# A change to a kernel

A Trainium2 kernel in raw Bass. Each change is traced through the code before it is run; then its result is given, and at the end why.

## The inputs

From the reference program:

~~~python
D_MODEL = 1024
BATCH = 1
SEQ = 1024
DEPTH = 2
SC_GROUPS = 8
SC_GROUP_DIM = 64
SC_WIDTH = SC_GROUPS * SC_GROUP_DIM
CONV_WIDTH = 3
ATT_HEADS = 8
HEAD_DIM = 64
IDX_HEADS = 4
IDX_DIM = 64
TOPK_MAX = 256
Q_BLOCK = 128
ROT_DIM = HEAD_DIM // 4
ROPE_THETA = 500000.0
IDX_SCALE = (IDX_HEADS * IDX_DIM) ** -0.5
ATT_SCALE = HEAD_DIM ** -0.5
SG_GROUPS = 8
SG_GROUP_DIM = 64
SG_WIDTH = SG_GROUPS * SG_GROUP_DIM
SG_CHUNK = 128
GLA_HEADS = 4
GLA_DK = 64
GLA_DV = 128
GLA_RANK = 16
GLA_CHUNK = 64
GATE_NORMALIZER = 16.0
D_FF = 2816
EPS = 1e-6
LN_EPS = 1e-5
N_EVEN = (DEPTH + 1) // 2
N_ODD = DEPTH // 2
EVEN_SIZES = (3 * SC_WIDTH, ATT_HEADS * HEAD_DIM, HEAD_DIM, HEAD_DIM, IDX_HEADS * IDX_DIM, IDX_DIM, IDX_HEADS)
EVEN_COLS = int(sum(EVEN_SIZES))
EVEN_SPLIT = tuple(int(c) for c in np.cumsum(EVEN_SIZES)[:-1])
EVEN_MIX = SC_WIDTH + ATT_HEADS * HEAD_DIM
ODD_COLS = int(sum(ODD_SIZES))
ODD_SPLIT = tuple(int(c) for c in np.cumsum(ODD_SIZES)[:-1])
def setup_inputs(seed: int = 0) -> dict:
    key = jax.random.key(seed)
    ks = iter(jax.random.split(key, 32))
    def nrm(shape, scale):
        return jax.random.normal(next(ks), shape, jnp.float32) * scale
    def gain(shape):
        return 1.0 + nrm(shape, 0.1)
    x = nrm((BATCH, SEQ, D_MODEL), 1.0)
    offsets = jax.random.randint(next(ks), (BATCH, 1), 0, 1024, dtype=jnp.int32)
    positions = jnp.arange(SEQ, dtype=jnp.int32)[None, :] + offsets
    return {
        'x': x,
        'positions': positions,
        'ev_norm': gain((N_EVEN, D_MODEL)),
        'ev_w_in': nrm((N_EVEN, D_MODEL, EVEN_COLS), D_MODEL ** -0.5),
        'sc_conv_w': nrm((N_EVEN, CONV_WIDTH, SC_WIDTH), CONV_WIDTH ** -0.5),
        'q_norm': gain((N_EVEN, HEAD_DIM)),
        'k_norm': gain((N_EVEN, HEAD_DIM)),
        'ev_w_out': nrm((N_EVEN, EVEN_MIX, D_MODEL), EVEN_MIX ** -0.5),
        'od_norm': gain((N_ODD, D_MODEL)),
        'od_w_in': nrm((N_ODD, D_MODEL, ODD_COLS), D_MODEL ** -0.5),
        'sg_ln_g': gain((N_ODD, SG_WIDTH)),
        'sg_ln_b': nrm((N_ODD, SG_WIDTH), 0.1),
        'sg_w': nrm((N_ODD, SG_GROUPS, SG_CHUNK, SG_CHUNK), SG_CHUNK ** -0.5),
        'sg_b': gain((N_ODD, SG_GROUPS, SG_CHUNK)),
        'gla_w_gate': nrm((N_ODD, GLA_RANK, GLA_HEADS * GLA_DK), GLA_RANK ** -0.5),
        'gla_b_gate': nrm((N_ODD, GLA_HEADS * GLA_DK), 0.1),
        'gla_o_norm': gain((N_ODD, GLA_DV)),
        'od_w_out': nrm((N_ODD, ODD_MIX, D_MODEL), ODD_MIX ** -0.5),
        'ffn_norm': gain((DEPTH, D_MODEL)),
        'ffn_w_up': nrm((DEPTH, D_MODEL, 2 * D_FF), D_MODEL ** -0.5),
        'ffn_conv_w': nrm((DEPTH, CONV_WIDTH, 2 * D_FF), CONV_WIDTH ** -0.5),
        'ffn_conv_b': nrm((DEPTH, 2 * D_FF), 0.01),
        'ffn_w_down': nrm((DEPTH, D_FF, D_MODEL), D_FF ** -0.5),
    }
def setup_inputs(seed=0):
    import zlib
    import numpy as np
    out = dict(_drawn_inputs(seed))
    spreads = {}
    factors = {'q_norm': 5.163, 'k_norm': 4.957, 'gla_b_gate': 4.522, 'ffn_conv_b': 6.054}
    for name, (base, spread) in spreads.items():
        noise = np.random.default_rng([zlib.crc32(name.encode()), seed]).standard_normal(out[name].shape)
        drawn = base * np.exp(spread * noise) if base else spread * noise
        out[name] = __import__('jax').numpy.asarray(drawn.astype(out[name].dtype))
    for name, factor in factors.items():
        out[name] = (out[name] * factor).astype(out[name].dtype)
    return out
~~~

## The kernel

This version passes the check below. Parts that the changes do not touch are left out, as marked.

~~~python
from contextlib import ExitStack
import concourse.bass as bass
from concourse import mybir
F32 = mybir.dt.float32
F16 = mybir.dt.float16
I32 = mybir.dt.int32
U8 = mybir.dt.uint8
ALU = mybir.AluOpType
ACT = mybir.ActivationFunctionType
AX_X = mybir.AxisListType.X
P = 128
D = 1024
T = 1024
KT = D // P
NB = T // P
HALF = 512
W_SCALE = 256.0
W_UNSCALE = 1.0 / W_SCALE
# ... lines 19 to 21 left out
HEADS, HD = 8, 64
# ... lines 23 to 40 left out
FT = D_FF // P
# ... lines 42 to 45 left out
BY_DVE = [4, 3]
ACT_GROUPS = [7, 2], [6, 5]
BY_ACT = ACT_GROUPS[1] + ACT_GROUPS[0]
SEARCH = BY_DVE + BY_ACT
# ... lines 50 to 52 left out
VECTOR_MIX_BITS = [at + MIX_EVERY * i for at in (MIX_PROD, MIX_NEAR_TAP, MIX_FAR_TAP, MIX_SECOND, MIX_LOW) for i in range(4)]
SHARED = 2
LOW_AT_BIT = {2: 1, 3: 4, 4: 6, 5: 9, 6: 12, 7: 14, 8: 17, 9: 20, 10: 22, 11: 25}
SEARCH_BEGIN_STEPS = 12
SHARED_BY_DVE = [bit for bit in range(SEARCH_BITS) if bit not in VECTOR_MIX_BITS]
# ... lines 58 to 63 stand in the diff
VEC_AT = {}
_n = 0
for _k, _v in VEC_ROWS.items():
    VEC_AT[_k] = _n
    _n += _v
NVEC = _n
POOL_NORMS = (1, 3)
def build(nc, t, out):
    ctx = ExitStack()
    with ctx:
# ... lines 74 to 80 left out
        xT = sb("xT", [P, KT, T])
# ... lines 82 to 85 left out
        work = sb("work", [P, 4, T])
# ... lines 87 to 97 left out
        arena_all = sb("arena", [P, A_FRONT + A_WORDS])
        arena = arena_all[:, A_FRONT:]
        def view(at, shape, dt=F32):
# ... lines 101 to 110 left out
            elif len(shape) == 3:
# ... lines 112 to 147 left out
        score = [view(8736 + score_at[b], [P * (b + 1)]) for b in range(NB)]
# ... lines 149 to 160 left out
        (S_V, S_CAND, S_COUNT, S_NEG, S_TAKE, S_NEGI, S_NEAR, S_TRY, S_BACK) = range(9)
        srch = sb("srch", [P, 9, 8])
        srch_i = srch[:].bitcast(I32)
# ... lines 164 to 166 left out
        for _c, _b in enumerate(SEARCH):
            _at = sum(P * (x + 1) for x in SEARCH[:_c])
# ... lines 169 to 173 left out
        last_signs = [sign_row[:, _at:_at + P * (SEARCH[0] + 1)], att[:, 1, 256:512].bitcast(F16)] + signs
# ... lines 175 to 235 left out
        w_parts, w_split, unit_done = sem("w_parts"), sem("w_split"), sem("unit_done")
# ... lines 237 to 239 left out
        tok_rms, tok_rstd, tok_normed = rms_ready, rstd_ready, rstd_spread
        hf_ready, hhi_ready, h_ready, h_ready_pool = sem("hf_ready"), sem("hhi_ready"), sem("h_ready"), sem("h_ready_pool")
        tm_done, tm_copied, tm_step, rms9_ready = sem("tm_done"), sem("tm_copied"), sem("tm_step"), sem("rms9_ready")
        tm_roped, tm_high, tm_low = sem("tm_roped"), sem("tm_high"), sem("tm_low")
        tm_turned, tm_evict_act, tm_evict_dve = sem("tm_turned"), sem("tm_evict_act"), sem("tm_evict_dve")
# ... lines 245 to 250 stand in the diff
        top_step, mask_ready = sem("top_step"), sem("mask_ready")
        cand_ready, act_counted = sem("cand_ready"), sem("act_counted")
        s_done, masked_max, exp_done = sem("s_done"), sem("masked_max"), sem("exp_done")
        p_turned, p_hi, p_lo = sem("p_turned"), sem("p_hi"), sem("p_lo")
        pv_done, o_ready = sem("pv_done"), sem("o_ready")
# ... lines 256 to 294 left out
        unit0, ring0 = {}, {}
        nu = nr = 0
        order = [("ev_tm", 8, 0), ("ev_sc", 12, 12), ("ev_out_a", 8, 8), ("ev_out", 8, 10), ("up0", 2, 2), ("plain0", 0, 4),
# ... lines 298 to 301 left out
        for name, count, ring in order:
            unit0[name], ring0[name] = nu, nr
# ... lines 304 to 308 left out
        def woven(kind, i):
            return unit0["down0c_and_tm"] + WOVEN.index((kind, i))
# ... lines 311 to 322 left out
        for _g, (_f0, _nf) in enumerate(GROUPS):
# ... lines 324 to 333 left out
        def group_of(f):
            return max(g for g, (f0, _) in enumerate(GROUPS) if f >= f0)
# ... lines 336 to 444 left out
        def early_pair(m):
            return pair(m % 3 if m < EARLY_ALONE else 0)
# ... lines 447 to 467 left out
        def _(sp):
# ... lines 469 to 510 left out
            def ffn_stream(layer):
# ... lines 512 to 521 left out
                sp.wait_ge(unit_done, ring0[("ev_out", "od_out")[layer]] + 1)
# ... lines 523 to 525 left out
                sp.wait_ge(w_split, unit0[f"up{layer}"] + 2)
# ... lines 527 to 574 left out
        def _(pool):
# ... lines 576 to 588 left out
            G = nc.gpsimd
# ... lines 590 to 626 left out
            def split(n, slot, src, scaled, hi, lo, ring=None, hi_by_act=False, low_at=None):
# ... lines 628 to 630 left out
                if ring is not None:
                    pool.wait_ge(unit_done, ring - 1)
# ... lines 633 to 640 left out
            def split_ring(n, u, words, ring, low_at=None):
                s = u % 2
                split(n, s, stage[:, s, 0:words], w_scaled[:, 0:words], w_hi[:, s, 0:words], w_lo[:, s, 0:words], ring, low_at=low_at)
# ... lines 644 to 671 left out
            def su_first(layer, p):
# ... lines 673 to 677 left out
                if p == 0:
                    pool.wait_ge(w_split, unit0[f"up{layer}"] + 2)
# ... lines 680 to 682 left out
                G.tensor_tensor(sums_a[:, 0, :], up[:, 0, :], up[:, 1, :], ALU.add).then_inc(su_sum, 1)
# ... lines 684 to 720 left out
            def split_woven(down_words):
                for n, (kind, i) in enumerate(WOVEN, unit0["down0c_and_tm"]):
# ... lines 723 to 739 left out
                    else:
# ... lines 741 to 743 left out
                        ring = None if late else ring0["down0c"] + (i if kind == "down" else 6 + i)
                        split(n, s, stage[:, s, 0:words], w_scaled[:, 0:words], hi, lo, ring)
            def ffn_split(layer):
# ... lines 747 to 772 left out
                for m in range(KT):
                    split_ring(unit0["down1c"] + m, m, nf * P, ring0["down1c"] + m)
            for i, k in enumerate(TW_BY_POOL):
# ... lines 776 to 795 left out
                nc.gpsimd.tensor_scalar(mix_hi[:, i, :], work[:, 1, :], 1.0, 1.0, ALU.mult, ALU.mult).then_inc(a_hi, 1)
            for u in range(12):
                split_ring(unit0["ev_sc"] + u, u, 1024, ring0["ev_sc"] + u if u >= 2 else None, LOW_AT_BIT.get(u))
                if u >= 3 and u % 3 == 0:
                    mixer_tap(u // 3 - 1)
                if u >= 3 and u % 3 == 1:
# ... lines 802 to 810 stand in the diff
                pool.wait_ge(ranked, b - 1)
                nc.gpsimd.tensor_scalar(s, s, value, -PENALTY, ALU.is_le, ALU.mult).then_inc(pick_step, 1)
                pool.wait_ge(pick_step, 2 * (b - 2) + 1)
                nc.gpsimd.tensor_tensor(s, s, capped[:, 0:L], ALU.add).then_inc(pick_step, 1)
                pool.wait_ge(pick_step, 2 * (b - 2) + 2)
                nc.gpsimd.tensor_tensor(s[:, 1:L], s[:, 1:L], capped[:, 0:L - 1], ALU.subtract).then_inc(picked, 1)
            split_section("ev_out", 2, 3, words=lambda u: (KT - EARLY_KS) * P)
            split_tail("ev_out", 6, (KT - EARLY_KS) * P)
# ... lines 819 to 824 left out
            pool.wait_ge(w_split, unit0["od_r_b"] + 2)
# ... lines 826 to 833 left out
            for j in range(6):
                n, s = unit0["od_out_a"] + j, j % 2
# ... lines 836 to 838 left out
                if j == 2:
# ... lines 840 to 843 left out
                    pool.wait_ge(unit_done, ring0["od_out_a"])
# ... lines 845 to 852 left out
        def _(pe):
# ... lines 854 to 913 left out
            def first_two_units(n):
                for hf in range(2):
                    for k in range(KT):
                        wait_tile(n, hf, k)
                        for slot in range(2):
# ... lines 919 to 923 left out
                            if hf == 1 and k == KT - 1:
                                last.then_inc(unit_done, 1)
# ... lines 926 to 942 left out
            def tail_units(base, nk, weights, hi, lo, k0, pairs, split_at, between):
                for hf in range(2):
                    for mi in range(2):
# ... lines 946 to 948 left out
                        for k in range(nk):
# ... lines 950 to 953 left out
                            if k == nk - 1:
                                last.then_inc(unit_done, 1)
# ... lines 956 to 968 left out
            def ffn(layer):
                c0 = 2 * FT * layer + 4
                pe.wait_ge(conv_done, c0)
                pe.wait_ge(w_split, unit0[f"up{layer}"] + 2)
# ... lines 973 to 982 left out
                def plain(p):
                    q, s = su_of(layer, p), bank_set(tile_of(p))
                    hi, lo = set_hi[q % 2][4], set_lo[q % 2][4]
                    for g in range(2):
# ... lines 987 to 1000 left out
                        last.then_inc(unit_done, 1)
                plain(FIRST)
                plain(SECOND)
                def down():
# ... lines 1005 to 1007 left out
                    def part(m, k0, k1):
# ... lines 1009 to 1016 left out
                        if k1 == nf:
                            last.then_inc(unit_done, 1)
# ... lines 1019 to 1023 left out
                    pe.wait_ge(w_split, unit0["down0c_and_tm"] + 1 if step == 2 else ready)
                    part(0, 0, nf - 1)
                    pe.wait_ge(w_split, unit0["down0c_and_tm"] + 2 if step == 2 else ready + 1)
# ... lines 1027 to 1029 left out
                    with pe.Fori(0, 2) as i:
                        for mi in range(2):
                            pe.wait_ge(x_added, i * 2 + (at + 3 + mi))
                            pe.wait_ge(w_split, i * (2 * step) + (ready + (2 + mi) * step))
                            three_pass(mi, nf, hid_hi, hid_lo, 0, pair(p0 + mi), True, True).then_inc(unit_done, 1)
# ... lines 1035 to 1094 left out
            def odd():
# ... lines 1096 to 1121 left out
                for u in range(2):
                    pe.wait_ge(otm_copied, NB - 1 + u)
                    pe.wait_ge(w_split, unit0["od_r_b"] + u + 1)
                    three_pass(u, 8, h_hi, h_lo, 0, pair(u), True, True).then_inc(unit_done, 1)
# ... lines 1126 to 1134 left out
                def project_u(i):
# ... lines 1136 to 1139 left out
                    pe.wait_ge(w_split, unit0["od_u"] + i + 1)
                    three_pass(i % 2, 8, h_hi, h_lo, 0, pair(i % 2), True, True).then_inc(unit_done, 1)
# ... lines 1142 to 1182 left out
                def project_kq(i):
# ... lines 1184 to 1190 left out
                    pe.wait_ge(w_split, unit0["od_kq"] + i + 1)
# ... lines 1192 to 1199 left out
                    last.then_inc(unit_done, 1)
# ... lines 1201 to 1214 left out
                def half_unit(piece):
                    j, part = divmod(piece, 2)
                    dst = pair(1 + 2 * (j % 2))
                    if part == 0:
# ... lines 1219 to 1223 left out
                        pe.wait_ge(w_split, unit0["od_out_a"] + j + 1)
# ... lines 1225 to 1230 left out
                    if part == 1:
                        last.then_inc(unit_done, 1)
# ... lines 1233 to 1269 left out
                def out_part(m, k0, k1):
# ... lines 1271 to 1279 left out
                    if k1 == KT:
                        last.then_inc(unit_done, 1)
# ... lines 1282 to 1289 left out
                pe.wait_ge(w_split, unit0["od_out"] + 1)
# ... lines 1291 to 1295 left out
                pe.wait_ge(w_split, unit0["od_out"] + 2)
# ... lines 1297 to 1300 left out
                with pe.Fori(0, 2) as i:
                    for mi in range(2):
                        pe.wait_ge(x_added, i * 2 + (2 + OD_AT + 1 + mi))
                        pe.wait_ge(w_split, i * 2 + (unit0["od_out"] + 3 + mi))
                        three_pass(mi, 4, mix_hi, mix_lo, 4, pair(HEAD_PAIR[mi]), True, True).then_inc(unit_done, 1)
                tail_units(OD_AT, 4, (tail_hi, tail_lo), mix_hi, mix_lo, 4, HEAD_PAIR,
                           [unit0["od_out_b"] + 5 + mi for mi in range(2)],
# ... lines 1308 to 1397 left out
            for n in range(12):
                pe.wait_ge((a_cg, a_prod, a_f)[n % 3], 1)
                if n >= 4:
                    i0, g0 = divmod(n - 4, 3)
                    pe.wait_ge((a_cg, a_prod, a_f)[g0], i0 + (2, 2, 3)[g0])
                pe.wait_ge(w_split, unit0["ev_sc"] + n + 1)
# ... lines 1404 to 1411 stand in the diff
                    for hf in range(2):
                        last = mm(early_pair(m)[:, hf * HALF:(hf + 1) * HALF], w, a[:, k, hf * HALF:(hf + 1) * HALF],
                                  start=(k == 0 and pss == 0), stop=(k == EARLY_KS - 1 and pss == 2))
                if k == EARLY_KS - 1:
                    last.then_inc(unit_done, 1)
            def early_unit(m):
                if m == 0:
                    pe.wait_ge(a_f, 5)
                elif m == 1:
                    pe.wait_ge(a_cg, 5)
                elif m == 2:
                    pe.wait_ge(a_prod, 5)
                else:
                    pe.wait_ge(early_added, EARLY0 + m - 2)
                pe.wait_ge(w_split, unit0["ev_out_a"] + m + 1)
                three_pass(m % 2, EARLY_KS, mix_hi, mix_lo, 0, early_pair(m), True, True).then_inc(unit_done, 1)
            def scores(n):
                b, h = divmod(n, HEADS)
                L = P * (b + 1)
# ... lines 1431 to 1437 stand in the diff
                        last = mm(dst[:, c:min(L, c + HALF)], q_st[:, h, b * P:(b + 1) * P],
# ... lines 1439 to 1444 stand in the diff
                    pe.wait_ge(exp_done, HEADS * b + h + 1)
                for tile in head_tiles[b, h]:
                    _, _, bank, s0, s1 = tiles[tile]
                    if tile >= 3:
                        pe.wait_ge(p_lo, tile - 2)
# ... lines 1450 to 1453 left out
            def weigh(n):
# ... lines 1455 to 1458 left out
                for s in range(b + 1):
                    for pss, (p_, v_) in enumerate(((pT_hi, v_hi), (pT_hi, v_lo), (pT_lo, v_hi))):
                        last = mm(ps[:, 6, h * HD:(h + 1) * HD], p_[:, h % 2, s * P:(s + 1) * P], v_[:, s, :],
                                  start=(s == 0 and pss == 0), stop=(s == b and pss == 2))
                last.then_inc(pv_done, 1)
            for m in range(EARLY_ALONE):
                early_unit(m)
# ... lines 1466 to 1472 stand in the diff
                b, h = divmod(n, HEADS)
                if n in EARLY_PIECES:
                    early_piece(*EARLY_PIECES[n])
                if n + 2 < HEADS * NB:
                    scores(n + 2)
# ... lines 1478 to 1486 left out
            with pe.Fori(0, 3) as i:
                for mi in range(2):
                    pe.wait_ge(x_added, i * 2 + (EV_AT + 1 + mi))
                    pe.wait_ge(w_split, i * 2 + (unit0["ev_out"] + 1 + mi))
                    three_pass(mi, KT - EARLY_KS, mix_hi, mix_lo, EARLY_KS, pair(mi), True, True,
                               {4: (p_lo, len(tiles))} if mi == 0 else {}).then_inc(unit_done, 1)
            tail_units(EV_AT, KT - EARLY_KS, (tail_hi, tail_lo), mix_hi, mix_lo, EARLY_KS, (0, 1),
                       [unit0["ev_out"] + 7 + mi for mi in range(2)],
# ... lines 1495 to 1499 left out
        def _(act):
# ... lines 1501 to 1507 left out
            def square_tokens(b):
# ... lines 1509 to 1511 left out
                A(work[:, b % 2, :], x_tok[:, b, :], ACT.Square, accum_out=rms8[:, b:b + 1]).then_inc(sq_ready, 1)
                act.wait_ge(sq_ready, b + 1)
                A(rms8[:, b:b + 1], rms8[:, b:b + 1], ACT.Sqrt, bias=eps[:, 0:1], scale=1.0 / D).then_inc(tok_rms, 1)
            def su_scale(layer, p):
                q = su_of(layer, p)
                act.wait_ge(su_landed, X0 + 32 * (q + 1))
                A(raw_pair(p), raw_pair(p), ACT.Copy, scale=W_SCALE).then_inc(su_scaled, 1)
            def scale_second(layer, u):
                q = su_of(layer, SECOND)
                act.wait_ge(su_landed, X0 + 32 * (q + 1))
                last = A(raw_of(SECOND, u), raw_of(SECOND, u), ACT.Copy, scale=W_SCALE)
                if u:
                    last.then_inc(su_scaled, 1)
            def first_raw_high(layer, u):
                q = su_of(layer, FIRST)
                act.wait_ge(su_scaled, X0 + q + 1)
                act.wait_ge(unit_done, ring0[f"up{layer}"])
# ... lines 1529 to 1535 left out
            def su_hi_raw(layer, p):
# ... lines 1537 to 1540 left out
                if p < 2:
                    act.wait_ge(unit_done, ring0[f"plain{layer}"] + 2 * p + 2)
# ... lines 1543 to 1553 left out
            def tw_high(k):
                act.wait_ge(x_landed[k], 32)
                A(tw_hi[:, k, :], tw_raw[k], ACT.Copy, scale=W_SCALE).then_inc(tw_hi_made, 1)
# ... lines 1557 to 1560 left out
            def first_high(m):
                hf, k = divmod(m, KT)
                act.wait_ge(hf_ready, m + 1)
                A(h_hi[:, k, hf * HALF:(hf + 1) * HALF], ps[:, 4 + m % 4, :], ACT.Copy,
                  scale=vec[:, VEC_AT["ev_norm"] + k:VEC_AT["ev_norm"] + k + 1]).then_inc(hhi_ready, 1)
# ... lines 1566 to 1586 left out
            def square(n, base, m, mi):
# ... lines 1588 to 1590 left out
                A(work[:, mi, :], xT[:, m, :], ACT.Square).then_inc(sq_ready, 1)
            def square_half(n, base, hf, mi):
                act.wait_ge(x_added, 2 + base + 7 + 2 * hf + mi)
                act.wait_ge(sq_added, sq_base(n) + 5 + mi)
                A(half_of(work[:, mi, :], hf), half_of(xT[:, 6 + mi, :], hf), ACT.Square).then_inc(sq_ready, 1)
            def root(n, hf):
                act.wait_ge(ssq_summed, 2 * (n - 1) + hf + 1)
                A(rms8[:, 4 * hf:4 * hf + 4], ps[:, 6, 4 * hf:4 * hf + 4], ACT.Sqrt, bias=eps[:, 0:1], scale=1.0 / D).then_inc(rms_ready, 1)
# ... lines 1599 to 1614 left out
            def tm_copy(b):
# ... lines 1616 to 1619 left out
                A(sq9[:], src[:, 0:NH_NORM * HD], ACT.Square, scale=W_UNSCALE)
                A(v_hi[:, b, :], src[:, V0:V0 + HD], ACT.Copy, scale=W_UNSCALE)
                A(iw_tok[:, b, :], src[:, IW0:IW0 + IH], ACT.Copy, scale=W_UNSCALE * IDX_SCALE)
                if b >= 2:
                    act.wait_ge(tm_low, b - 1)
                A(tm[:, b % 2, :], src[:, 0:EV_TM], ACT.Copy, scale=W_UNSCALE).then_inc(tm_copied, 1)
            def tm_rms(b):
                act.wait_ge(tm_step, TM_STEPS * b + 1)
                A(rms9[:, b % 2, 0:9], small[:, 16 * (b % 2):16 * (b % 2) + 9], ACT.Sqrt, bias=eps[:, 0:1],
                  scale=1.0 / HD).then_inc(rms9_ready, 1)
            def tm_hi(b):
# ... lines 1631 to 1638 left out
                A(split_keys(par)[:, :, 0], doubled(par), ACT.Copy).then_inc(tm_high, 1)
# ... lines 1640 to 1669 left out
            def mixer_gate(i):
                act.wait_ge(unit_done, ring0["ev_sc"] + 3 * i + 1)
                if i >= 1:
                    act.wait_ge(a_prod, i + 1)
                A(work[:, 0, :], pair(3 * i % 4), ACT.Copy, scale=W_UNSCALE).then_inc(a_cg, 1)
            def mixer_last_tap():
                act.wait_ge(a_prod, 5)
                A(work[:, 2, :], work[:, 1, :], ACT.Copy,
                  scale=vec[:, VEC_AT["sc_conv"] + 11:VEC_AT["sc_conv"] + 12]).then_inc(a_tap, 1)
# ... lines 1679 to 1681 left out
            def sign_count(b):
                c = SEARCH.index(b)
                return A(signs[c - len(BY_DVE)], score[b][:], ACT.Sign, bias=srch[:, S_CAND, c:c + 1],
                         accum_out=srch[:, S_COUNT, c:c + 1])
            for bit in range(SEARCH_BITS):
# ... lines 1687 to 1690 left out
                last.then_inc(act_counted, 1)
                act.wait_ge(cand_ready, 2 * bit + 1)
                for b in ACT_GROUPS[1]:
                    last = sign_count(b)
                last.then_inc(act_counted, 1)
                if bit in MIX_GATE_BITS:
                    mixer_gate(MIX_GATE_BITS.index(bit))
# ... lines 1698 to 1708 stand in the diff
                for tile in head_tiles[b, h]:
                    (hi, lo), turned = turned_parts(tile)
                    act.wait_ge(p_turned, tile + 1)
                    A(hi, turned, ACT.Copy).then_inc(p_hi, 1)
            for n in range(HEADS * NB + 1):
                b, h = divmod(n, HEADS)
                if n < HEADS * NB:
                    act.wait_ge(masked_max, n + 1)
                    A(att[:, h % 2, 0:P * (b + 1)], att[:, h % 2, 0:P * (b + 1)], ACT.Exp, bias=low2[:, h % 2:h % 2 + 1], scale=-1.0,
                      accum_out=sums[:, b % 2, h:h + 1]).then_inc(exp_done, 1)
# ... lines 1719 to 1724 left out
            def residual_squares(base, n):
                with act.Fori(0, 3) as i:
# ... lines 1727 to 1730 left out
            def ffn(layer):
# ... lines 1732 to 1739 left out
                def tap2(f, g):
                    s = bank_set(f)
                    if f < 3:
                        act.wait_ge(unit_done, ring0[f"up{layer}"] + 2 * f + g + 1)
                    if f < 2:
                        act.wait_ge(hid_done, 2 + c0)
                    else:
                        if g:
                            act.wait_ge(hid_f, c0 + f - 1)
                        elif blocked(f - 2):
# ... lines 1750 to 1754 left out
                    A(work[:, 2 * s + g, :], pair(2 * s + g), ACT.Identity, bias=fvec[:, layer, f + (6 + g) * FT:f + (6 + g) * FT + 1],
                      scale=fvec[:, layer, f + (4 + g) * FT:f + (4 + g) * FT + 1]).then_inc(tap2_done, 1)
# ... lines 1757 to 1764 left out
                def highs(f):
# ... lines 1766 to 1769 left out
                    elif f % 2 == 0:
# ... lines 1771 to 1815 left out
                act.wait_ge(unit_done, ring0[f"plain{layer}"] + 4)
# ... lines 1817 to 1841 left out
            def odd():
                norm(2, DOWN_AT[0, len(GROUPS) - 1])
                def gate_silu(i):
                    act.wait_ge(unit_done, ring0[f"od_r_{'ab'[i // 2]}"] + i % 2 + 1)
                    A((r01, r23)[i // 2][:, i % 2, :], pair(i % 2), ACT.Silu, scale=W_UNSCALE).then_inc(go_silu, 1)
# ... lines 1847 to 1851 left out
                def tm(b, par, b1):
                    act.wait_ge(otm_done, b1)
                    after_register_wait()
                    A(vv[:, bass.ds(b, 1), :].rearrange("p a c -> p (a c)"), ps[:, 2 * par, :], ACT.Gelu, scale=W_UNSCALE,
                      accum_out=vstat[:, 0, bass.ds(b, 1)]).then_inc(otm_gelu, 1)
                    A(gv[:, bass.ds(b, 1), :].rearrange("p a c -> p (a c)"), ps[:, 2 * par + 1, :], ACT.Copy,
                      scale=W_UNSCALE).then_inc(otm_copied, 1)
# ... lines 1859 to 1861 left out
                    A(work[:, par, 0:SG], vv[:, bass.ds(b, 1), :].rearrange("p a c -> p (a c)"), ACT.Square,
                      accum_out=vstat[:, 2, bass.ds(b, 1)]).then_inc(otm_sq, 1)
# ... lines 1864 to 1867 left out
                A(vstat[:, 3, :], vstat[:, 2, :], ACT.Sqrt, bias=eps[:, 1:2], scale=1.0 / SG).then_inc(ln_rms, 1)
                gate_silu(2)
                gate_silu(3)
                G = 1.0 / GATE_NORM
                act.wait_ge(glr_done, 1)
                A(glr, ps[0:RANK, 6:8, :].rearrange("p a b -> p (a b)"), ACT.Copy, scale=W_UNSCALE).then_inc(glr_copied, 1)
                for p in range(2):
                    act.wait_ge(z_abs, p + 1)
                    A(work[:, 2 + p, :], pair(2 + p), ACT.Abs, bias=vec[:, VEC_AT["gate_b"] + p:VEC_AT["gate_b"] + p + 1]).then_inc(z_exp, 1)
                    act.wait_ge(z_exp, 3 * p + 1)
                    A(work[:, 2 + p, :], work[:, 2 + p, :], ACT.Exp, scale=-1.0).then_inc(z_exp, 1)
                    act.wait_ge(z_exp, 3 * p + 2)
                    A(work[:, 2 + p, :], work[:, 2 + p, :], ACT.Ln, bias=ones[:, 0:1]).then_inc(z_exp, 1)
                def gate_exps(p):
                    act.wait_ge(dk_diff, p + 1)
                    A(work[:, 2 + p, :], work[:, 2 + p, :], ACT.Exp, scale=G).then_inc(dk_exp, 1)
                    if p == 0:
                        A(qb[0], cum[0], ACT.Exp, scale=G).then_inc(q_exp, 1)
                    A(chunk_decay[:, p, :], cum[p].rearrange("p (n c) -> p n c", c=GC)[:, :, GC - 1], ACT.Exp,
                      scale=G).then_inc(decay_ready, 1)
                for i in range(4):
# ... lines 1889 to 1891 left out
                    act.wait_ge(unit_done, ring0["od_u"] + i + 1)
                    if i >= 1:
                        act.wait_ge(sg_f, i)
                    A(work[:, 0, :], pair(i % 2), ACT.Gelu, scale=W_UNSCALE).then_inc(u_gelu, 1)
                    act.wait_ge(sg_f, i + 1)
                    A(mix_hi[:, i, :], work[:, 1, :], ACT.Copy).then_inc(sg_hi, 1)
                def copy_unit(name, i, dst, scale):
                    act.wait_ge(unit_done, ring0[name] + i + 1)
                    A(dst, pair((0, 3)[i % 2]), ACT.Copy, scale=scale).then_inc(kq_copied, 1)
                def level_exp(n):
                    act.wait_ge(lv_diff, n + 1)
                    A(work[:, n % 2, :], work[:, n % 2, :], ACT.Exp, scale=G).then_inc(lv_exp, 1)
# ... lines 1904 to 1922 left out
                A(qb[1], cum[1], ACT.Exp, scale=G).then_inc(q_exp, 1)
# ... lines 1924 to 1958 left out
                def square_out(h):
                    act.wait_ge(go_done, h + 1)
                    src = pair(HEAD_PAIR[h])
                    for b in range(NB):
                        last = A(stat[:, h % 2, b * P:(b + 1) * P], src[:, b * P:(b + 1) * P], ACT.Square,
                                 accum_out=gla_rms[:, h, b:b + 1])
                    last.then_inc(go_sq, 1)
                    act.wait_ge(go_sq, h + 1)
                    A(gla_rms[:, h, :], gla_rms[:, h, :], ACT.Sqrt, bias=eps[:, 0:1], scale=1.0 / DV).then_inc(go_rms, 1)
# ... lines 1968 to 1980 left out
            def tile_high(i):
# ... lines 1982 to 1984 left out
                A(otw_hi[:, i, :], stage[:, n % 2, :], ACT.Copy, scale=W_SCALE).then_inc(w_parts, 1)
# ... lines 1986 to 1996 left out
        def _(dve):
# ... lines 1998 to 2045 left out
            def conv_vectors():
                dve.wait_ge(vec_turned, 2)
                for layer in range(2):
                    src = ps[:, 4, layer * 176:(layer + 1) * 176]
                    V.tensor_scalar(fvec[:, layer, 0:6 * FT], src[:, 0:6 * FT], W_UNSCALE, None, ALU.mult).then_inc(dve_filled, 1)
                    last = V.tensor_copy(fvec[:, layer, 6 * FT:8 * FT], src[:, 6 * FT:8 * FT])
                last.then_inc(vec_ready, 1)
            def add_square(n, m, src):
                dve.wait_ge(sq_ready, m + (sq_base(n) + 1))
                dve.wait_ge(sq_added, m + sq_base(n))
                V.tensor_tensor(ssq, ssq, work[:, src, :], ALU.add).then_inc(sq_added, 1)
            def add_square_half(n, mi, hf):
                dve.wait_ge(sq_ready, sq_base(n) + 7 + 2 * hf + mi)
                dve.wait_ge(sq_added, sq_base(n) + 6 + 2 * hf + mi)
                V.tensor_tensor(half_of(ssq, hf), half_of(ssq, hf), half_of(work[:, mi, :], hf), ALU.add).then_inc(sq_added, 1)
# ... lines 2061 to 2142 left out
            def tm_sum(b):
                dve.wait_ge(tm_copied, b + 1)
                V.tensor_reduce(small[:, 16 * (b % 2):16 * (b % 2) + 9], sq9[:].rearrange("p (h d) -> p h d", d=HD), AX_X,
                                ALU.add).then_inc(tm_step, 1)
            def tm_rotate(b):
# ... lines 2148 to 2155 left out
                dve.wait_ge(rms9_ready, b + 1)
# ... lines 2157 to 2173 left out
            def tm_lo(b):
                par = b % 2
                dve.wait_ge(tm_high, b + 1)
# ... lines 2177 to 2185 left out
            def add_index(b, *heads):
                L = P * (b + 1)
                for h in heads:
# ... lines 2189 to 2193 left out
                    else:
                        dve.wait_ge(idx_added, n)
                        V.scalar_tensor_tensor(out=score[b][:], in0=relu_buf[:, n % 2, 0:L], scalar=iw_tok[:, b, h:h + 1],
                                               in1=score[b][:], op0=ALU.mult, op1=ALU.add).then_inc(idx_added, 1)
# ... lines 2198 to 2238 left out
            def search_begin():
# ... lines 2240 to 2255 left out
                V.tensor_scalar(srch_i[:, S_CAND, allc], srch_i[:, S_V, allc], 1 << 30, None, ALU.bitwise_or).then_inc(cand_ready, 1)
# ... lines 2257 to 2270 left out
            def search_bit(bit, between):
# ... lines 2272 to 2282 left out
                dve.wait_ge(act_counted, 2 * bit + 1)
# ... lines 2284 to 2289 left out
                dve.wait_ge(act_counted, 2 * bit + 2)
# ... lines 2291 to 2294 left out
            def resolve_limits():
# ... lines 2296 to 2307 left out
                V.tensor_scalar(srch[:, S_V, allc], srch[:, S_TRY, allc], -1.0, None, ALU.mult).then_inc(cand_ready, 1)
# ... lines 2309 to 2320 left out
            def resolve_room():
                dve.wait_ge(act_counted, 2 * SEARCH_BITS + 1)
# ... lines 2323 to 2327 left out
            def rank_equal(b):
                c, L = SEARCH.index(b), P * (b + 1)
                ts_(V.tensor_scalar(equal_row[:, 0:L], score[b], srch[:, S_BACK, c:c + 1], PENALTY, ALU.is_equal, ALU.mult))
            def rank_scan(b, part, parts):
                c, at, end = SEARCH.index(b), P * (b + 1) * part // parts, P * (b + 1) * (part + 1) // parts
                if part == 0 and b >= 4:
                    dve.wait_ge(picked, b - 3)
                ins = V.tensor_tensor_scan(work[:, b % 2, at:end], equal_row[:, at:end],
                                           srch[:, S_COUNT, c:c + 1].broadcast_to([P, end - at]),
                                           work[:, b % 2, at - 1:at] if part else 0.0, ALU.add, ALU.min)
# ... lines 2338 to 2345 left out
            def mixer_prod(i):
                dve.wait_ge(unit_done, ring0["ev_sc"] + 3 * i + 2)
# ... lines 2348 to 2350 left out
                V.scalar_tensor_tensor(out=work[:, 1, :], in0=pair((3 * i + 1) % 4), scalar=W_UNSCALE, in1=work[:, 0, :],
                                       op0=ALU.mult, op1=ALU.mult).then_inc(a_prod, 1)
            def mixer_tap(i, j):
# ... lines 2354 to 2358 left out
                V.scalar_tensor_tensor(out=work[:, 2, s:], in0=work[:, 1, 0:T - s], scalar=vec[:, tap + 4 * j + i:tap + 4 * j + i + 1],
                                       in1=work[:, 2, s:], op0=ALU.mult, op1=ALU.add).then_inc(a_step, 1)
            def mixer_second(i):
                dve.wait_ge(a_step, 2 * i + 2)
                dve.wait_ge(unit_done, ring0["ev_sc"] + 3 * i + 3)
                V.scalar_tensor_tensor(out=work[:, 1, :], in0=pair((3 * i + 2) % 4), scalar=W_UNSCALE, in1=work[:, 2, :],
# ... lines 2365 to 2368 left out
            def add_early(m):
                dve.wait_ge(unit_done, ring0["ev_out_a"] + m + 1)
                V.scalar_tensor_tensor(out=xT[:, m, :], in0=early_pair(m), scalar=W_UNSCALE, in1=xT[:, m, :],
                                       op0=ALU.mult, op1=ALU.add).then_inc(early_added, 1)
# ... lines 2373 to 2390 left out
            def attend(n0, n1):
                for n in range(n0, n1):
                    b, h = divmod(n, HEADS)
                    if n < HEADS * NB:
# ... lines 2395 to 2400 left out
                        V.tensor_tensor_reduce(att[:, h % 2, 0:L], score_banks(b, h)[:, 0:L], score[b][:], -ATT_SCALE,
                                               -CAUSAL_FILL, ALU.add, ALU.min, low2[:, h % 2:h % 2 + 1]).then_inc(masked_max, 1)
# ... lines 2403 to 2421 left out
            add_early(0)
            resolve_limits()
            add_early(1)
            count_part(S_TRY, 0)
            add_early(2)
# ... lines 2427 to 2448 stand in the diff
                    V.scalar_tensor_tensor(out=xT[:, m, :], in0=pair(pair0 + step * mi), scalar=W_UNSCALE, in1=xT[:, m, :],
                                           op0=ALU.mult, op1=ALU.add).then_inc(x_added, 1)
                with dve.Fori(0, 3) as i:
                    for mi in range(2):
                        add_tile(i * 2 + mi, mi)
# ... lines 2454 to 2459 left out
            def ffn(layer):
# ... lines 2461 to 2466 left out
                def top_sum(n):
                    out_, a, b, op = ((n22, n22, n12, ALU.subtract), (n12, n12, n11, ALU.subtract),
                                      (n11, n22, n11, ALU.add), (n21, n21, n11, ALU.subtract))[n]
# ... lines 2470 to 2472 left out
                def cross(p, step):
# ... lines 2474 to 2482 left out
                    V.tensor_tensor(out_, a, b, ALU.add).then_inc(cross_step, 1)
                def conv(f, taps=None):
                    for g in taps or ((0, 1) if f < 3 else (1, 0)):
# ... lines 2486 to 2488 left out
                        for j in (1, 0):
                            t0, tap = 2 - j, f + (2 * j + g) * FT
                            V.scalar_tensor_tensor(out=acc[:, t0:], in0=y[:, 0:T - t0], scalar=fvec[:, layer, tap:tap + 1],
                                                   in1=acc[:, t0:], op0=ALU.mult,
                                                   op1=ALU.add).then_inc(conv_step if j else conv_done, 1)
# ... lines 2494 to 2500 left out
                def low(f, op, src, last=False, two=False):
# ... lines 2502 to 2508 left out
                    elif f % 2 and op in (B21, T2):
# ... lines 2510 to 2524 left out
                def chain_end(f):
# ... lines 2526 to 2531 left out
                    elif f % 2:
# ... lines 2533 to 2542 left out
                    elif not late(f):
# ... lines 2544 to 2548 left out
                def add_tiles(p, u):
# ... lines 2550 to 2553 left out
                    V.scalar_tensor_tensor(out=xT[:, m, :], in0=pair(2 * bank_of(p) + u), scalar=W_UNSCALE, in1=xT[:, m, :],
                                           op0=ALU.mult, op1=ALU.add).then_inc(x_added, 1)
# ... lines 2556 to 2614 left out
            def odd():
# ... lines 2616 to 2631 left out
                for b in range(NB):
# ... lines 2633 to 2635 left out
                    V.tensor_tensor(vv[:, b, :], vv[:, b, :], ln_b, ALU.add).then_inc(vv_ready, 1)
# ... lines 2637 to 2640 left out
                for p in range(2):
                    gb = vec[:, VEC_AT["gate_b"] + p:VEC_AT["gate_b"] + p + 1]
                    dve.wait_ge(z_done, p + 1)
                    V.tensor_scalar(cum[p], pair(2 + p), gb, 0.0, ALU.add, ALU.min).then_inc(z_abs, 1)
                dve.wait_ge(keep_step, 2)
                for p in range(2):
# ... lines 2647 to 2649 left out
                    V.tensor_tensor_scan(cum[p], keep, cum[p], 0.0, ALU.mult, ALU.add).then_inc(cum_ready, 1)
# ... lines 2651 to 2654 left out
                for i in range(4):
# ... lines 2656 to 2658 left out
                    V.tensor_tensor(work[:, 1, :].rearrange("p (c t) -> p c t", t=P),
                                    pair(2 + i % 2).rearrange("p (c t) -> p c t", t=P),
                                    sg_bias[:, i, :].unsqueeze(1).broadcast_to([P, NB, P]), ALU.add).then_inc(sg_step, 1)
# ... lines 2662 to 2666 left out
                def states(p):
# ... lines 2668 to 2670 left out
                    for n in range(NCH - 1):
                        dve.wait_ge(state_step, NCH * p + n + 1)
                        V.scalar_tensor_tensor(out=state[:, p, n + 1, :], in0=state[:, p, n, :], scalar=chunk_decay[:, p, n:n + 1],
                                               in1=pair(2 * p + n % 2)[:, n // 2 * P:(n // 2 + 1) * P],
                                               op0=ALU.mult, op1=ALU.add).then_inc(state_step, 1)
# ... lines 2676 to 2739 left out
                def add_half(j):
                    dve.wait_ge(unit_done, ring0["od_out_a"] + j + 1)
                    V.scalar_tensor_tensor(out=xT[:, 2 + j, :], in0=pair(1 + 2 * (j % 2)), scalar=W_UNSCALE, in1=xT[:, 2 + j, :],
                                           op0=ALU.mult, op1=ALU.add).then_inc(half_added, 1)
# ... lines 2744 to 2827 left out
~~~

## The check

Each version is built for the chip and then run in the instruction-level simulator with its race detector on. The run must end, and the outputs must be finite and agree with the reference within bounds. A version can fail by a data race, a semaphore race, a deadlock, NaN or inf, wrong values, a read of memory that it has not written, or a refusal by the build. The simulator fills memory that was never written with NaN and refuses most reads of bytes that still belong to an earlier tile.

## Change 1, to the kernel above

~~~diff
--- before.py
+++ after.py
@@ -58,6 +58,8 @@
 SIGN_BIT = -2 ** 31
 EARLY_KS = 3
 EARLY_ALONE = 6
+EARLY_BY_VECTOR = 3
+COPY_ROWS = {3: 3, 4: 0, 5: 3}
 EARLY_PIECES = {2 + 2 * i: (EARLY_ALONE + i // EARLY_KS, i % EARLY_KS) for i in range((8 - EARLY_ALONE) * EARLY_KS)}
 OUT_AFTER = 4
 VEC_ROWS = {"ev_norm": 8, "od_norm": 8, "ffn_norm": 16, "sc_conv": 12, "gate_b": 2, "o_norm": 1}
@@ -245,6 +247,8 @@
         rope_step, rope_act = sem("rope_step"), sem("rope_act")
         half_added, HALF0 = rope_step, ROPE_STEPS
         early_added, EARLY0 = rope_act, 7
+        early_copied, COPIED0 = rms9_ready, NB
+        copy_added, COPY_ADDED0 = tm_high, NB
         gate_high, GATE_HIGH0 = pos_turned, 1
         gate_low, GATE_LOW0 = gain_made, 2
         idx_done, relu_ready, idx_added = sem("idx_done"), sem("relu_ready"), sem("idx_added")
@@ -802,9 +806,19 @@
                     mixer_high(u // 3 - 1)
             split_ring(unit0["ev_out_a"], 0, EARLY_KS * P, ring0["ev_out_a"])
             split_ring(unit0["ev_out_a"] + 1, 1, EARLY_KS * P, ring0["ev_out_a"] + 1)
-            with pool.Fori(0, 3) as i:
+            with pool.Fori(0, 1) as i:
                 for u in range(2):
                     split_ring(unit0["ev_out_a"] + 2 + u + i * 2, u, EARLY_KS * P, ring0["ev_out_a"] + 2 + u + i * 2)
+            def add_copied(m):
+                pool.wait_ge(early_copied, COPIED0 + m - EARLY_BY_VECTOR + 1)
+                nc.gpsimd.tensor_tensor(xT[:, m, :], xT[:, m, :], work[:, COPY_ROWS[m], :], ALU.add).then_inc(copy_added, 1)
+            split_ring(unit0["ev_out_a"] + 4, 0, EARLY_KS * P, ring0["ev_out_a"] + 4)
+            split_ring(unit0["ev_out_a"] + 5, 1, EARLY_KS * P, ring0["ev_out_a"] + 5)
+            add_copied(3)
+            split_ring(unit0["ev_out_a"] + 6, 0, EARLY_KS * P, ring0["ev_out_a"] + 6)
+            add_copied(4)
+            split_ring(unit0["ev_out_a"] + 7, 1, EARLY_KS * P, ring0["ev_out_a"] + 7)
+            add_copied(5)
             for b in range(2, NB):
                 c, L = SEARCH.index(b), P * (b + 1)
                 s, value, capped = score[b], srch[:, S_BACK, c:c + 1], work[:, b % 2, :]
@@ -1404,8 +1418,11 @@
                 three_pass(n % 2, 8, h_hi, h_lo, 0, pair(n % 4), True, True).then_inc(unit_done, 1)
             pe.wait_ge(a_mix, EARLY_KS)
             def early_piece(m, k):
+                if k == 0 and m == EARLY_ALONE:
+                    pe.wait_ge(early_copied, COPIED0 + 1)
+                elif k == 0:
+                    pe.wait_ge(early_added, EARLY0 + EARLY_BY_VECTOR + m - EARLY_ALONE)
                 if k == 0:
-                    pe.wait_ge(early_added, EARLY0 + m)
                     pe.wait_ge(w_split, unit0["ev_out_a"] + m + 1)
                 wh, wl = (k_of(w[:, m % 2, :], EARLY_KS)[:, k, :] for w in (w_hi, w_lo))
                 for pss, (w, a) in enumerate(((wh, mix_hi), (wh, mix_lo), (wl, mix_hi))):
@@ -1431,7 +1448,7 @@
                 if n >= 2:
                     pe.wait_ge(masked_max, n - 1)
                 if n == 4 * HEADS:
-                    pe.wait_ge(early_added, EARLY0 + KT)
+                    pe.wait_ge(early_added, EARLY0 + KT - EARLY_ALONE + EARLY_BY_VECTOR)
                 dst = score_banks(b, h)
                 for c in range(0, L, HALF):
                     for rows in (k_hh, k_ll):
@@ -1439,6 +1456,8 @@
                                   rows[:, c:min(L, c + HALF)], start=(rows is k_hh), stop=(rows is k_ll))
                 last.then_inc(s_done, 1)
             def turn(b, h):
+                if b == 0 and h == 0:
+                    pe.wait_ge(early_copied, COPIED0 + 3)
                 if h is None:
                     pe.wait_ge(o_ready, b + 1)
                 else:
@@ -1466,7 +1485,7 @@
             pe.wait_ge(a_cg, 5)
             pe.wait_ge(a_prod, 5)
             pe.wait_ge(a_f, 6)
-            pe.wait_ge(early_added, EARLY0 + EARLY_ALONE)
+            pe.wait_ge(early_copied, COPIED0 + 2)
             scores(0)
             scores(1)
             for n in range(HEADS * NB):
@@ -1698,11 +1717,21 @@
                 if bit == MIX_PROD + 3 * MIX_EVERY:
                     mixer_last_tap()
             act.wait_ge(cand_ready, 2 * SEARCH_BITS + 2)
-            for c, b in enumerate(SEARCH):
-                last = A(last_signs[c], score[b][:], ACT.Sign, bias=srch[:, S_V, c:c + 1],
-                         accum_out=srch[:, S_CAND, c:c + 1])
-            last.then_inc(act_counted, 1)
+            def copy_early(m):
+                if m - EARLY_BY_VECTOR >= 2:
+                    act.wait_ge(copy_added, COPY_ADDED0 + m - EARLY_BY_VECTOR - 1)
+                act.wait_ge(unit_done, ring0["ev_out_a"] + m + 1)
+                A(work[:, COPY_ROWS[m], :], early_pair(m), ACT.Copy, scale=W_UNSCALE).then_inc(early_copied, 1)
+            def last_sign_sums(columns):
+                for c in columns:
+                    last = A(last_signs[c], score[SEARCH[c]][:], ACT.Sign, bias=srch[:, S_V, c:c + 1], accum_out=srch[:, S_CAND, c:c + 1])
+                return last
+            last_sign_sums(range(0, 2))
+            copy_early(3)
+            last_sign_sums(range(2, len(SEARCH))).then_inc(act_counted, 1)
+            copy_early(4)
             mixer_last_high()
+            copy_early(5)
             def evict(b, h):
                 if h is not None and HEADS * b + h >= 2:
                     act.wait_ge(pv_done, HEADS * b + h - 1)
@@ -2427,22 +2456,22 @@
             mixer_second(3)
             count_part(S_TRY, 1)
             resolve_take()
-            for m in range(3, EARLY_ALONE):
-                add_early(m)
             attend(0, 2)
             resolve_room()
+            dve.wait_ge(copy_added, COPY_ADDED0 + 2)
             rank(2)
             for n in range(2, HEADS * NB + 2):
                 attend(n, n + 1)
                 if n == 5:
                     mixer_low(3)
+                    dve.wait_ge(copy_added, COPY_ADDED0 + 3)
                 m, k = EARLY_PIECES.get(n - 1, (0, 0))
                 if k == EARLY_KS - 1:
                     add_early(m)
             V.memset(small[:, 59:60], 0.0).then_inc(x_added, 2)
             output(NB - 1)
             evict(NB - 1, None)
-            dve.wait_ge(early_added, EARLY0 + KT)
+            dve.wait_ge(early_added, EARLY0 + KT - EARLY_ALONE + EARLY_BY_VECTOR)
             def residual(name, n, pair0=0, step=1):
                 def add_tile(m, mi):
                     dve.wait_ge(unit_done, m + (ring0[name] + 1))
~~~

### Trace

1. Hunks in order.
 - Constants: `EARLY_BY_VECTOR = 3`, `COPY_ROWS = {3: 3, 4: 0, 5: 3}`, which are rows of `work`.
 - Semaphores: `early_copied` is `rms9_ready` from base 8; `copy_added` is `tm_high` from base 8.
 - Pool: `Fori(0, 3)` becomes `Fori(0, 1)`, splits of units 4 to 7 are unrolled, and three `add_copied` read `work` rows and update `xT` tiles 3, 4, 5.
 - PE: new waits in `early_piece`, in `scores` at n == 32, in `turn(0, 0)` and before `scores(0)`.
 - ACT: the last sign sums are split at column 2; `copy_early` 3, 4, 5 move PSUM pairs to `work`.
 - DVE: `add_early` of 3, 4, 5 goes; waits on `copy_added` come before `rank(2)` and at n == 5; the final `early_added` target changes.

2. Semaphore bases. `tm_rms(b)` ends in `.then_inc(rms9_ready, 1)` once per block, on ACT, so 8 after NB blocks. The new increments are also on ACT, giving 9, 10, 11. Old DVE waits are `rms9_ready, b + 1`, at most 8. `tm_hi` gives `tm_high` 8 from ACT; Pool then gives 9, 10, 11. Could a Pool increment arrive while ACT still owes one of its 8? `add_copied(3)` waits `early_copied` 9, which ACT gives after all its projection work, and DVE's `tm_lo` needed each `tm_high`. The order is strict. Other users of these semaphores in left-out lines cannot be judged.

3. `early_added` count. DVE now adds tiles 0, 1, 2, then 6 and 7: final EARLY0+5. The new targets are `KT - EARLY_ALONE + EARLY_BY_VECTOR` = 8-6+3 = 5, which agrees. `early_unit` 3, 4, 5 wait EARLY0+1, +2, +3: tiles 0, 1, 2, whose pairs 0, 1, 2 they reuse. `early_piece(7, 0)` waits EARLY0+3+7-6 = +4, which is tile 6. These agree.

4. PSUM hand-over. `early_pair` puts tiles 3, 4, 5 in pairs 0, 1, 2 and tiles 6, 7 in pair 0. Piece (6, 0) runs at n = 2 and waits COPIED0+1, so tile 3 has left pair 0. Piece (7, 0) at n = 8 follows tile 6's add. `scores(0)` waits COPIED0+2: pairs 0 and 1 are empty, pair 2 perhaps not. `turn(0, 0)` waits COPIED0+3. Does a score of block 0 land in pair 2? `score_banks` is left out. Pair 0 belongs to the early pieces during blocks 0 to 3 and `scores(32)` must wait until those are added, which fits scores in pair 1 first and pairs 0 and 1 later. `weigh` uses bank 6, in pair 3, whose last mixer reader is covered by `a_f` 6. The printed lines show no conflict.

5. ACT row reuse. `copy_early(3)` writes row 3 with no wait on a former user. Printed mixer lines use rows 0, 1, 2 and `rank_scan` rows 0 and 1; no printed line of this phase uses row 3. Where `signs` and `equal_row` live is left out. `copy_early(4)` writes row 0: the last reader is `mixer_prod(3)`, whose increment makes `a_prod` 5, and ACT waits `a_prod, 5` in `mixer_last_tap` earlier on its own queue. That closes row 0. `copy_early(5)` rewrites row 3 after `copy_added` COPY_ADDED0+5-3-1 = +1, Pool's completed read of tile 3.

6. DVE against rows 0 and 3. `rank(2)` scans into `work[:, 0]`; the wait on COPY_ADDED0+2 before it orders it after Pool read tile 4 there. Row 1 belongs to `mixer_low(3)`, untouched by the copies. Tile 5 in row 3 may still be live during `rank(2)`; only an `equal_row` in row 3 would hurt, and its location is left out.

7. Pool's operands. `nc.gpsimd.tensor_tensor(xT, xT, work, ALU.add)` is fp32 with all operands in SBUF; the PSUM read stays on ACT, respecting the Trainium skill's PSUM page, which gives GpSimd no PSUM access. Its input is waited for by semaphore after ACT completes. Elements stay in their own partitions, so the Q7 core warning does not bite. The sum is W_UNSCALE times the pair plus `xT`, the same formula as before.

8. Pool order and deadlock. The loop runs once: units 2, 3. Split 4 waits `unit_done` ring0+3, units 0 to 2; split 5 waits ring0+4, units 0 to 3. Unit 3 needs only DVE's tile 0. Then `add_copied(3)` waits ACT's copy 3. Does that copy need anything Pool gives later? ACT waits `cand_ready`, then two sign sums, then unit 3. DVE reaches that `cand_ready` through `resolve_limits` and `resolve_take`, with `add_early(0..2)` in between; those need units 0 to 2, split already. No cycle.

9. Further along: split 6 waits units 0 to 4. Unit 5 was split before `add_copied(3)`, so PE can finish it. `add_copied(4)` waits copy 4, which follows the remaining sign sums and unit 4. Split 7 waits units 0 to 5, then `add_copied(5)` waits copy 5, which needs `mixer_last_high`, unit 5 and `copy_added` +1. `mixer_last_high` rests on `mixer_second(3)`, placed on DVE before `attend(0, 2)`. All are reachable.

10. DVE and PE loop. `attend(0, 2)` needs scores 0 and 1, which need COPIED0+2; ACT gives that after `resolve_take`, ahead of attend on DVE. `resolve_room` needs `act_counted`, incremented on the last of the second batch, before copy 4. ACT is FIFO, and that later increment stands for the first two sums too. `Exp` of n = 0 follows copy 5, which needs no Exp. `turn(0, 0)` waits copy 5, also free of PE's later work. DVE's n == 5 wait needs split 7, which needs units 0 to 5 only, not the pieces. No cycle closes.

11. `xT` tiles 3 to 5. DVE's residual adds into them come after the n == 5 wait for COPY_ADDED0+3, so all three Pool writes are complete. ACT's squares follow `x_added`, given after those adds. Pool's own writes follow unit 3 to 5, long after `xT` was first filled. Tiles 6, 7 stay with DVE. No two engines write one tile unordered.

12. Att and sign overlap. `last_signs[1]` writes `att[:, 1, 256:512]`. The first attends write columns 0:128, and now scores wait for copy 4, issued after every sign on ACT. The new order is tighter than the old.

13. Weighing. Every count (9 to 11, EARLY0+5), every printed row reuse and every pair hand-over closes. The riskiest access is `copy_early(4)` and `rank(2)` sharing `work[:, 0]`, closed by `dve.wait_ge(copy_added, COPY_ADDED0 + 2)`. What stays open is the unseen layout of `equal_row`, `signs` and `score_banks`, where an alias would give a data race. The forecast is a pass.

Verdict before the run: it passes the check (chance of passing: 72 in 100).

### Result

The version passed the check. It also gave the right result on a Trainium2 chip.

## Why change 1 passed

A near version failed with a data race:

~~~text
RaceCondition: Single-core race (core 0)
READ(arena) without proper synchronization with prior op WRITE(arena) which is Pool instruction #118, but this READ is only synchronized with Pool instructions through #116.
Prior Instruction I-1014 :  PL TensorScalarPtr out=[dt.float16@arena_set:[[52288, 128], [1, 384]]] in=[dt.float32@stage_set:[[2048, 128], [1, 384]], 256, 1] op0=AluOpType.mult reverse0=False op1=AluOpType.mult reverse1=False apply_transpose=False is_tensor_scalar_addr=False is_scalar_tensor_tensor=False is_tensor_tensor_scan=False negate_second_output=False  update:S[w_parts]++1
[cut]
~~~

From that version to this one:

~~~diff
--- before.py
+++ after.py
@@ -1423,4 +1423,5 @@
                 elif k == 0:
                     pe.wait_ge(early_added, EARLY0 + EARLY_BY_VECTOR + m - EARLY_ALONE)
+                if k == 0:
                     pe.wait_ge(w_split, unit0["ev_out_a"] + m + 1)
                 wh, wl = (k_of(w[:, m % 2, :], EARLY_KS)[:, k, :] for w in (w_hi, w_lo))
@@ -2464,4 +2465,5 @@
                 if n == 5:
                     mixer_low(3)
+                    dve.wait_ge(copy_added, COPY_ADDED0 + 3)
                 m, k = EARLY_PIECES.get(n - 1, (0, 0))
                 if k == EARLY_KS - 1:
@@ -2471,5 +2473,4 @@
             evict(NB - 1, None)
             dve.wait_ge(early_added, EARLY0 + KT - EARLY_ALONE + EARLY_BY_VECTOR)
-            dve.wait_ge(copy_added, COPY_ADDED0 + 3)
             def residual(name, n, pair0=0, step=1):
                 def add_tile(m, mi):
~~~

The easiest place to break was `early_piece`, where the change rebuilt the wait for k == 0. Piece (6, 0) needs pair 0 emptied, now by ACT's copy of tile 3, and piece (7, 0) needs tile 6 added, so the `early_added` wait became an `if`/`elif`. The weight wait still runs for both tiles: `pe.wait_ge(w_split, unit0["ev_out_a"] + m + 1)` stands under its own `if k == 0:`.

In the near version that second `if k == 0:` is missing, so the weight wait falls into the `elif` and m == 6 skips it. The message fits: a READ of the arena is synchronized with Pool only through #116, while the write is #118, a Pool multiply by 256 to float16 out of `stage`, updating `w_parts`, which is a weight split. The reader is not named in the part of the message that is printed; likely it is PE's first matmul of piece (6, 0), reading weights of unit 6 that Pool splits after `add_copied(3)`. The rule, from the message, is that a read must have proper synchronization with the prior write.

The near version also places the `COPY_ADDED0 + 3` wait after the loop instead of at n == 5; the message does not concern it, and that difference alone was not run.

The kernel before the change was safe because both waits stood under one `if k == 0:`.

The trace in hindsight. No step that the forecast rests on is shown false. Steps 8 and 10 place ACT's release after `resolve_take`, but the only printed `cand_ready` increment after the search stands under `resolve_limits`, which DVE runs right after `add_early(0)`; an earlier release adds no cycle. Steps 8 to 10, which trace the splits, copies and waits without a cycle, and step 4 on the hand-over of pair 0 carried the forecast. Recounted: COPIED0 is 8, so the copies give 9 to 11, and `early_added` ends at EARLY0+5.

One gap: step 3 and step 4 treat only the `early_added` and `early_copied` waits of `early_piece`; the weight wait beside them, where the near version broke, was never checked.

Steps 4, 5 and 6 left `score_banks`, `signs` and `equal_row` open. The pass settles for the simulator that no unordered overlap was detected there; the chip run shows only a right result.

To carry over. When a wait's condition is split into `if`/`elif` branches, check that each wait after it, such as the one for freshly split weights, is still reached on every branch.
